# A change to a kernel

A Trainium2 kernel in Tile. Each change is traced through the code before it is run; then its result is given, and at the end why.

## The inputs

From the reference program:

~~~python
D_MODEL = 1024
BATCH = 1
SEQ = 1024
DEPTH = 1
DEC_BATCH = 8
DEC_SEQ = 1
PAST_LEN = 8192
PAGE_SIZE = 128
N_HEADS = 8
HEAD_DIM_K = 128
HEAD_DIM_V = 128
QK_DIM = N_HEADS * HEAD_DIM_K
V_DIM = N_HEADS * HEAD_DIM_V
QKV_DIM = 2 * QK_DIM + V_DIM
SHORT_CONV = 4
CHUNK = 64
CONF_DIM = D_MODEL // 2
CONF_CONV = 31
D_FF = 2816
FFN_CONV = 3
IN_COLS = QKV_DIM + V_DIM + 2 * N_HEADS + 2 * CONF_DIM + 2 * D_MODEL
NORM_EPS = 1e-6
kernel_name = "hybrid_gated_deltanet_conformer_convffn_step"
_first_inputs = setup_inputs
_narrow_inputs = setup_inputs
~~~

The reference program's inputs, by name, type and shape:

~~~text
x_prompt: float32 [1, 1024, 1024]
x_sample: float32 [8, 1, 1024]
state_delta: float32 [1, 8, 8, 128, 128]
state_qkv_conv: float32 [1, 8, 3, 3072]
state_conf_conv: float32 [1, 8, 30, 512]
state_ffn_conv: float32 [1, 8, 2, 5632]
norm_mix_w: float32 [1, 1024]
w_in: float32 [1, 1024, 7184]
conv_qkv_w: float32 [1, 4, 3072]
a_log: float32 [1, 8]
dt_bias: float32 [1, 8]
delta_norm_w: float32 [1, 128]
w_o_delta: float32 [1, 1024, 1024]
conf_conv_w: float32 [1, 31, 512]
conf_conv_b: float32 [1, 512]
conf_ln_w: float32 [1, 512]
conf_ln_b: float32 [1, 512]
w_o_conf: float32 [1, 512, 1024]
w_out: float32 [1, 1024, 1024]
norm_ffn_w: float32 [1, 1024]
w_up: float32 [1, 1024, 5632]
ffn_conv_w: float32 [1, 3, 5632]
ffn_conv_b: float32 [1, 5632]
w_down: float32 [1, 2816, 1024]
norm_final_w: float32 [1024]
~~~

## The kernel

This version passes the check below. Parts that the changes do not touch are left out, as marked.

~~~python
from contextlib import ExitStack
import numpy as np
import concourse.bass as bass
import concourse.tile as tile
from concourse import mybir
F32 = mybir.dt.float32
F32R = mybir.dt.float32r
I32 = mybir.dt.int32
AF = mybir.ActivationFunctionType
ALU = mybir.AluOpType
PSUM = bass.MemoryType.PSUM
DRAM = bass.MemoryType.DRAM
P = 128
D = 1024
KT = D // P
T = 1024
NB = 8
NT = T + NB
TH = 344
NTH = 3
NH = 8
NC = T // P
HB = 32
CONF = 512
CI = CONF // P
CW = 31
SC = 4
FF = 2816
NF = FF // P
FW = 3
EPS = 1e-6
Q = NT // 4
HB2 = 2 * Q
KH = KT // 2
FH = NF // 2
MAGIC = 1597463007.0
ZP = 3
QS = float(P) ** -0.5
C_ID = 0
C_TRI = 128
C_X0 = 256
C_MEAN = C_X0 + 256
C_N = C_MEAN + 128
C_MID = C_N
C_SUF = C_MID + 128
C_ALL = C_SUF + 128
IN_SHAPES = dict(
# ... lines 48 to 54 left out
OUT_SHAPES = dict(
# ... lines 56 to 58 left out
def body(tc, I, O):
    nc = tc.nc
    top = ExitStack()
    R = dict(reuse_waits="tile")
    def mul(out, a, b):
        nc.vector.tensor_tensor(out=out, in0=a, in1=b, op=ALU.mult)
    def add(out, a, b):
        nc.vector.tensor_tensor(out=out, in0=a, in1=b, op=ALU.add)
    def sub(out, a, b):
        nc.vector.tensor_tensor(out=out, in0=a, in1=b, op=ALU.subtract)
    def stt(out, a, s, b, op0, op1):
        nc.vector.scalar_tensor_tensor(out=out, in0=a, scalar=s, in1=b, op0=op0, op1=op1)
    def split(hi, lo, x):
        nc.scalar.copy(hi, x)
        sub(lo, x, hi.bitcast(F32))
    with top:
        top.enter_context(tc.manual_schedule(engines={mybir.EngineType.PE}))
        dram = top.enter_context(tc.tile_pool(name="dram", bufs=1, space=DRAM))
        cp = top.enter_context(tc.tile_pool(name="const", bufs=1, side="left", **R))
        wst, ast, mst = ExitStack(), ExitStack(), ExitStack()
        wp = wst.enter_context(tc.tile_pool(name="wp", bufs=2, side="left", **R))
        ap = ast.enter_context(tc.tile_pool(name="act", bufs=1, side="left", **R))
        mmp = mst.enter_context(tc.tile_pool(name="mmp", bufs=2, space=PSUM, **R))
        const = cp.tile([P, C_N], F32, name="const")
        ident = const[:, C_ID:C_ID + P]
        ones = cp.tile([P, P], F32, name="ones")
# ... lines 85 to 88 left out
        nrm = cp.tile([P, 3, KT], F32, name="nrm")
        th = [(t * TH, TH, TH if t < 2 else T - 2 * TH) for t in range(NTH)]
        def rsqrt(out, x, pool, shape, iters=3):
            t = pool.tile(shape, F32, tag="rs_t", name="rs_t")
            nc.vector.tensor_scalar(out=out.bitcast(I32), in0=x.bitcast(I32), scalar1=-0.5, scalar2=MAGIC,
                                    op0=ALU.mult, op1=ALU.add)
            for _ in range(iters):
                mul(t, out, out)
                stt(t, t, -0.5, x, ALU.mult, ALU.mult)
                stt(out, t, 1.5, out, ALU.add, ALU.mult)
# ... lines 99 to 114 left out
        def load_w(src, pool, htag="whi", ltag="wlo", bufs=3):
            kt = src.shape[1]
            hi = pool.tile([P, kt, P], F32R, tag=htag, name="whi", bufs=bufs)
            lo = pool.tile([P, kt, P], F32R, tag=ltag, name="wlo", bufs=bufs)
            return split_w(src, hi, lo)
        def split_w(src, hi, lo):
            kt = src.shape[1]
            for k in range(0, kt, 4):
                raw = wp.tile([P, 4, P], F32, tag="wraw", name="wraw")
                nc.sync.dma_start(raw, src[:, k:k + 4, :])
                nc.scalar.copy(hi[:, k:k + 4], raw)
                weng["e"].tensor_tensor(out=lo[:, k:k + 4], in0=raw, in1=hi[:, k:k + 4].bitcast(F32), op=ALU.subtract)
            return hi, lo
        def next_w():
            while wstate["i"] < wstate["n"] and len(wstate["ready"]) < 3:
                wstate["ready"].append(load_w(wlist[wstate["i"]], wp))
                wstate["i"] += 1
            return wstate["ready"].pop(0)
        bg = []
        def tick():
            for job in list(bg):
                if job["wait"] > 1:
                    job["wait"] -= 1
                    continue
                try:
                    job["wait"] = int(2 * (next(job["gen"]) or 1))
                except StopIteration:
                    job["done"] = True
                    bg.remove(job)
        def spawn(gen, wait=1):
            job = dict(gen=gen, wait=wait, done=False)
            bg.append(job)
            return job
        def finish(job):
            while not job["done"]:
                tick()
        def gemm(ps, w, rhs, kt, sel=None):
# ... lines 152 to 164 left out
        def mmtile():
            return mmp.tile([P, TH], F32, tag="mm", name="mm")
        cst = ExitStack()
        cf = cst.enter_context(tc.tile_pool(name="conf", bufs=1, side="left", **R))
        hhi = [ap.tile([P, KT, TH], F32R, tag=f"ahi{t}", name=f"hhi{t}") for t in range(NTH)]
        hlo = [ap.tile([P, KT, TH], F32R, tag=f"alo{t}", name=f"hlo{t}") for t in range(NTH)]
        def hrhs(t):
            return (lambda k: hhi[t][:, k, :]), (lambda k: hlo[t][:, k, :])
        def col_rsqrt_g(pool, ps1, ps2, acc, w, scale, wait=4, urgent=False):
# ... lines 174 to 176 left out
            r = pool.tile([P, nj], F32, tag="nrm_r", name="nrm_r", bufs=2)
            x = pool.tile([P, nj], F32, tag="nrm_x", name="nrm_x", bufs=2)
# ... lines 179 to 195 left out
        cqw = cp.tile([P, NH, 3, SC], F32, name="cqw")
        ccw = cp.tile([P, CI, CW], F32, name="ccw")
        ccv = cp.tile([P, 3, CI], F32, name="ccv")
        dnw = cp.tile([P, 1], F32, name="dnw")
        bab = cp.tile([16, 1], F32, name="bab")
        alog = cp.tile([P, NH], F32, name="alog")
        d_gc = dram.tile([2, NH * NC, P], F32, name="d_gc")
        d_dec = dram.tile([2, NB, NH], F32, name="d_dec")
        d_og = dram.tile([NH, P, T], F32, name="d_og")
        d_c = dram.tile([CI, P, T], F32, name="d_c")
        d_ga = dram.tile([KT, P, NT], F32, name="d_ga")
        d_gb = dram.tile([KT, P, NT], F32, name="d_gb")
        d_ch = dram.tile([CI, P, NT], F32, name="d_ch")
        d_vn = dram.tile([NH, NB, P], F32, name="d_vn")
        d_x1 = dram.tile([KT, P, NT], F32, name="d_x1")
        d_y = dram.tile([NF, P, NT], F32, name="d_y")
        hs = ExitStack()
        dp = hs.enter_context(tc.tile_pool(name="dp", bufs=1, side="right", **R))
        zdec = dp.tile([P, NH, NB], F32, name="zdec")
        cdec = dp.tile([P, CI, NB], F32, name="cdec")
        bdec = dp.tile([P, NB, NH], F32, name="bdec")
        adec = dp.tile([P, NB, NH], F32, name="adec")
        od = dp.tile([P, NH, NB], F32, name="od")
        ogd = dp.tile([P, NH, NB], F32, name="ogd")
        sgp = hs.enter_context(tc.tile_pool(name="sgp", bufs=4, side="right", **R))
        hstk = ExitStack()
        flags = dict()
        Xs = []
        hp = hstk.enter_context(tc.tile_pool(name="hp", bufs=1, side="right", **R))
        pst = hs.enter_context(tc.tile_pool(name="pst", bufs=3, space=PSUM, **R))
        psc = hs.enter_context(tc.tile_pool(name="psc", bufs=1, space=PSUM, **R))
        qpo = hp.tile([P, 24, SC - 1], F32, name="qpo")
        cpo = cf.tile([P, CI, CW - 1], F32, name="cpo")
        tt = hp.tile([P, NC, P], F32, name="tt")
        nc.gpsimd.memset(tt, 0.0)
        def trp():
            return pst.tile([P, 512], F32, tag="tr", name="tr")
        def load_x(t, between={}):
            t0 = t * TH
            slots = ((hp, "vs", 1), (hp, "am", 2), (hp, "vb", 1), (hp, "oo", 1)), \
                ((hp, "vT", 1), (hp, "ab", 1), (hp, "gr", 1), (hp, "Sb", 1)), \
                ((hp, "zT", 1), (hp, "am", 2), (hp, "pt", 2), (hp, "kt", 1))
            xs_ = [p.tile([P, 2, TH], F32, tag=g, name="xt", bufs=b) for p, g, b in slots[t]]
            for k in range(0, KT, 2):
                nc.sync.dma_start(xs_[k // 2], I["xT"][k:k + 2, :, t0:t0 + TH].rearrange("k p t -> p k t"))
                if k in between:
                    between[k]()
            return [xs_[k // 2][:, k % 2, :] for k in range(KT)]
        def apply1(t, xk, rb, pk=()):
            for k in range(KT):
                stt(xk[k], xk[k], nrm[:, 0, k:k + 1], rb, ALU.mult, ALU.mult)
                nc.scalar.copy(hhi[t][:, k, :], xk[k])
            for k in range(KT):
                ins = (nc.gpsimd if k in pk else nc.vector).tensor_tensor(
                    out=hlo[t][:, k, :], in0=xk[k], in1=hhi[t][:, k, :].bitcast(F32), op=ALU.subtract)
            return ins
        last = {}
        def norm1(t, xk, acc, wait):
            if wait:
                yield wait
            rb = yield from col_rsqrt_g(hp, trp, trp, acc, TH, 1.0 / D, 4, True)
            last[t] = apply1(t, xk, rb, () if t == 1 else (2, 4, 6))
        w0, w1, w2 = [[wp.tile([P, KT, P], F32R, tag=g, name=g, bufs=3) for g in ("whi", "wlo")] for _ in range(3)]
        raw0 = [wp.tile([P, 4, P], F32, tag="wraw", name="wraw") for _ in range(2)]
        raw1 = cf.tile([P, KT, P], F32, tag="cacc", name="raw1")
        raw2 = hp.tile([P, KT, P], F32, tag="kT", name="raw2", bufs=2)
        acc1, acc2 = [hp.tile([P, 2, TH], F32, tag="kT", name="accs", bufs=2)[:, i, :] for i in range(2)]
        acc0 = hp.tile([P, TH], F32, tag="xs", name="acc0")
        sqt = [hp.tile([P, TH], F32, tag="raw", name="sq", bufs=2) for _ in range(2)]
        qs = [hp.tile([P, 2, TH], F32, tag="qT", name="sq", bufs=2) for _ in range(2)]
        sqt += [qs[0][:, 0, :], qs[0][:, 1, :], qs[1][:, 0, :]]
        acc1b = qs[1][:, 1, :]
        def raw_load(i):
            return lambda: nc.sync.dma_start(raw0[i], wlist[0][:, 4 * i:4 * i + 4, :])
        def sq_add(acc, x, first, eng=nc.gpsimd):
            if first:
                nc.scalar.activation(acc, x, AF.Square)
                return
            sq = sqt.pop(0)
            sqt.append(sq)
            nc.scalar.activation(sq, x, AF.Square)
            eng.tensor_tensor(out=acc, in0=acc, in1=sq, op=ALU.add)
        def split_h(w, raw, i):
            split(w[0][:, 4 * i:4 * i + 4], w[1][:, 4 * i:4 * i + 4], raw)
        with tc.manual_schedule(engines={mybir.EngineType.DVE, mybir.EngineType.Activation}):
            dmy = hp.tile([P, 1], F32, tag="fx", name="dmy")
# ... lines 282 to 311 left out
        NG = NH * NC
        bcol = hp.tile([P, NH, NC], F32, name="bcol")
        gcc = hp.tile([P, NH, NC], F32, name="gcc")
        gam = hp.tile([P, NH, NC], F32, name="gam")
        eg = hp.tile([P, NH, NC], F32, name="eg")
        gl = hp.tile([P, NH, NC], F32, name="gl")
        def tiles3(todo):
            for t in range(NTH):
                for w, ev in todo:
                    ps = mmtile()
                    gemm(ps, w, hrhs(t), KT)
                    ev(t, ps, *th[t])
        def first_tiles(evs):
            rb0 = hp.tile([P, TH], F32, tag="zs", name="rb0")
            ws = []
            nj = {}
            def norm0():
                rb = yield from col_rsqrt_g(hp, trp, trp, acc0, TH, 1.0 / D, 4, True)
                nc.scalar.copy(rb0, rb)
            def renorm0():
                yield 6
                with tc.issue_after(last[2].ins):
                    apply1(0, x0, rb0, (2, 4, 6))
# ... lines 335 to 374 left out
        def beta_alpha(bas):
            scr = hp.tile([P, T], F32, tag="vs", name="scr")
            used = dict(n=0)
            cum = hp.tile([P, 2, P], F32, tag="kt", name="cum")
            nc.sync.dma_start(cum.rearrange("p a b -> p (a b)"), I["const"][:, C_N:C_ALL])
            mid, suf = cum[:, 0], cum[:, 1]
            def carve(*sh):
                n = int(np.prod(sh))
                o, used["n"] = used["n"], used["n"] + n
                v = scr[:, o:o + n]
                return v.rearrange("p (c e) -> p c e", e=sh[-1]) if len(sh) > 1 else v
# ... lines 386 to 443 left out
        def qkv_tile(h, j, dst, sq):
            w = cqw[:, h, j, :]
            raws = []
            def ev(t, ps, t0, n, npr):
                raw = hp.tile([P, SC - 1 + TH], F32, tag="raw", name="raw", bufs=2)
# ... lines 449 to 463 left out
        def z_tile(h, dst):
            def ev(t, ps, t0, n, npr):
                nc.scalar.activation(dst[:, t0:t0 + npr], ps[:, 0:npr], AF.Silu)
                if t == 2:
                    nc.scalar.activation(zdec[:, h, :], ps[:, npr:n], AF.Silu)
            tiles3([(next_w(), ev)])
        def glu_tiles(i):
            u = cf.tile([P, CW - 1 + T], F32, tag="u", name="u")
            stc = cf.tile([P, NB, CW], F32, tag="stc", name="stc")
# ... lines 473 to 475 left out
            def ev_b(t, ps, t0, n, npr, rb=None):
                sbs[t] = cf.tile([P, TH], F32, tag="sb", name="sb")
                if rb is not None:
                    mul(sbs[t], ps, rb)
                    ps = sbs[t]
                nc.scalar.activation(sbs[t], ps, AF.Tanh, scale=0.5)
                if rb is None:
                    nc.gpsimd.tensor_scalar(out=sbs[t], in0=sbs[t], scalar1=0.5, scalar2=0.5, op0=ALU.mult, op1=ALU.add)
            def ev_a(t, ps, t0, n, npr, rb=None):
                if rb is not None:
                    stt(sbs[t], sbs[t], 1.0, rb, ALU.add, ALU.mult)
                    stt(u[:, CW - 1 + t0:CW - 1 + t0 + npr], ps[:, 0:npr], 0.5, sbs[t][:, 0:npr], ALU.mult, ALU.mult)
                    return
                mul(u[:, CW - 1 + t0:CW - 1 + t0 + npr], ps[:, 0:npr], sbs[t][:, 0:npr])
                if t == 2:
                    mul(stc[:, :, CW - 1], ps[:, npr:n], sbs[t][:, npr:n])
# ... lines 492 to 497 left out
        def conf_conv(i, u, stc):
            nc.sync.dma_start(O["cs"][i], stc)
            acc = cf.tile([P, T], F32, tag="cacc", name="cacc")
# ... lines 501 to 511 left out
        CP = NT // 4
        def conf_norm():
            for q in range(4):
                t0 = q * CP
                c = cf.tile([P, CI, CP], F32, tag="u", name="c")
                scr = cf.tile([P, 3, CP], F32, tag="cacc", name="cscr")
# ... lines 518 to 540 left out
        def gate_ev(dst):
            def ev(t, ps, t0, n, npr):
                sg = sgp.tile([P, TH], F32, tag="sg", name="sg")
                nc.scalar.activation(sg, ps, AF.Tanh, scale=0.5)
                nc.scalar.dma_start(dst[:, t0:t0 + n], sg)
            return ev
        def gate(dst):
            tiles3([(next_w(), gate_ev(dst))])
        cs = [slice(c * P, (c + 1) * P) for c in range(NC)]
        def flip(src):
            ty = hp.tile([P, T], F32, tag="ty", name="ty")
            d_t = dram.tile([P, T], F32, tag="d_t", name="d_t", bufs=2)
            nc.vector.transpose(out=ty, in_=src.rearrange("p (c b r) -> p b c r", b=4, r=HB))
            nc.gpsimd.dma_start(d_t, ty)
            tv = hp.tile([P, T], F32, tag="ty", name="tv")
            dv = d_t.rearrange("(a r) (b x) -> b r a x", r=HB, b=4)
            for b in range(4):
                nc.gpsimd.dma_start(tv[HB * b:HB * (b + 1)].rearrange("p (a x) -> p a x", a=4), dv[b])
            return tv.rearrange("p (a c s) -> p c a s", a=4, c=NC)
        def turn(src):
            for half in range(2):
                g = trp()
                gv = g.rearrange("p (c i) -> p c i", i=P)
                for i in range(4):
                    nc.tensor.transpose(gv[:, i, :], src[:, cs[half * 4 + i]], ident)
                yield half, gv
        def sumsq(src, ss, h):
            if h in (0, NH - 1):
                for half, gv in turn(src):
                    for i in range(4):
                        c = half * 4 + i
                        jk = hp.tile([P, P], F32, tag="jk", name="jk")
# ... lines 573 to 577 left out
            for c in range(NC):
                jk = hp.tile([P, P], F32, tag="jk", name="jk")
                nc.scalar.activation(jk.rearrange("p (a s) -> p a s", a=4), tv[:, c], AF.Square,
                                     accum_out=ss[:, c:c + 1])
        def delta_a(X):
# ... lines 583 to 587 left out
            d_a = dram.tile([4, NC, HB, HB], F32, tag="d_a", name="d_a", bufs=2)
            d_x = dram.tile([HB, 4, NC, HB], F32, tag="d_x", name="d_x", bufs=2)
            gr = hp.tile([P, NC, P], F32, tag="gr", name="gr")
# ... lines 591 to 593 left out
            am = hp.tile([P, NC, P], F32, tag="am", name="am", bufs=2)
# ... lines 595 to 598 left out
            pt = hp.tile([P, NC, P], F32, tag="pt", name="pt", bufs=2)
# ... lines 600 to 603 left out
            ss = hp.tile([P, NC], F32, tag="ss", name="ss")
            for half in range(2):
# ... lines 606 to 610 left out
                for i in range(4):
                    c = half * 4 + i
                    jk = hp.tile([P, P], F32, tag="jk", name="jk")
# ... lines 614 to 617 left out
            rk = hp.tile([P, NC], F32, tag="rk", name="rk")
            sc = hp.tile([P, 4, NC], F32, tag="sc", name="sc", bufs=2)
# ... lines 620 to 633 left out
            ab = hp.tile([P, HB, HB], F32, tag="ab", name="ab")
# ... lines 635 to 637 left out
            xx = hp.tile([P, HB, 8], F32, tag="xx", name="xx")
            nc.gpsimd.tensor_copy(xx.rearrange("p i s -> p (i s)"), X0c)
            yield 4
            tmp = hp.tile([P, HB, 8], F32, tag="xt", name="xt")
# ... lines 642 to 648 left out
            xr = hp.tile([P, 8, HB], F32, tag="xt", name="xr")
# ... lines 650 to 652 left out
            dt = hp.tile([P, NC, HB], F32, tag="dt", name="dt")
# ... lines 654 to 658 left out
        def delta_q(X):
# ... lines 660 to 664 left out
            gr2 = hp.tile([P, NC, P], F32, tag="gr", name="gr2")
# ... lines 666 to 676 left out
            ss = hp.tile([P, NC], F32, tag="ss", name="ss")
# ... lines 678 to 681 left out
        def delta_b(X):
# ... lines 683 to 687 left out
            kt = hp.tile([P, NC, P], F32, tag="kt", name="kt")
            vs = hp.tile([P, NC, P], F32, tag="vs", name="vs")
# ... lines 690 to 712 left out
            zs = hp.tile([P, NC, HB], F32, tag="zs", name="zs")
            xs = hp.tile([P, NC, HB], F32, tag="xs", name="xs")
# ... lines 715 to 722 left out
            yield 2
            tp_ = trp()
            tv = tp_[:, 0:256].rearrange("p (c i) -> p c i", i=HB)
            for c in range(NC):
                for e in ev:
                    nc.tensor.matmul(tv[e, c, :], xs[e, c, :], zs[e, c, :], start=True, stop=True)
            with tc.high_priority():
                for e, o in zip(ev, odd):
                    nc.scalar.copy(tt[e, :, o], tv[e])
            yield 2
            t1p = trp()
            t1v = t1p.rearrange("p (c i) -> p c i", i=64)
            z2p = trp()
            z2v = z2p.rearrange("p (c i) -> p c i", i=64)
            for c in range(NC):
                nc.tensor.transpose(t1v[0:64, c, :], tt[0:64, c, 0:64], ident[0:64, 0:64])
            for c in range(NC):
                nc.tensor.matmul(z2v[0:64, c, :], am[64:128, c, 0:64], tt[64:128, c, 64:128], start=True, stop=True)
            t1 = hp.tile([64, NC, 64], F32, tag="zs", name="t1")
            z2 = hp.tile([64, NC, 64], F32, tag="xs", name="z2")
            with tc.high_priority():
                nc.scalar.copy(t1, t1v[0:64])
                nc.scalar.activation(z2, z2v[0:64], AF.Copy, scale=-1.0)
            yield 2
            t2p = trp()
            t2v = t2p.rearrange("p (c i) -> p c i", i=64)
            for c in range(NC):
                nc.tensor.matmul(t2v[0:64, c, :], t1[:, c, :], z2[:, c, :], start=True, stop=True)
            with tc.high_priority():
                nc.scalar.copy(tt[0:64, :, 64:128], t2v[0:64])
            X["merged"] = True
            yield 2
            while h > 0 and not Xs[h - 1].get("free"):
                yield
            S = None
            oo = hp.tile([P, NC, P], F32, tag="oo", name="oo")
            ms = hp.tile([P, NC], F32, tag="ms", name="ms", bufs=2)
            for c in range(NC):
                if c > 0:
                    pk = psc.tile([P, P], F32, tag="ch", name="pk")
                    nc.tensor.matmul(pk, kT[:, cs[c]], S, start=True, stop=True)
                    with tc.high_priority():
                        stt(vs[:, c, :], pk, nc1g[:, c:c + 1], vs[:, c, :], ALU.mult, ALU.add)
                    yield 1.5
                pv = psc.tile([P, P], F32, tag="ch", name="pv")
                nc.tensor.matmul(pv, tt[:, c, :], vs[:, c, :], start=True, stop=True)
                vn = hp.tile([P, P], F32, tag="vn", name="vn", bufs=2)
                with tc.high_priority():
                    nc.scalar.copy(vn, pv)
                po = psc.tile([P, P], F32, tag="o", name="po")
                if c > 0:
                    nc.tensor.matmul(po, qT[:, cs[c]], S, start=True, stop=False)
                yield 1
                psS = psc.tile([P, P], F32, tag="S", name="psS")
                nc.tensor.matmul(psS, kt[:, c, :], vn, start=True, stop=True)
                Sn = hp.tile([P, P], F32, tag="S", name="S", bufs=2)
                with tc.high_priority():
                    if c > 0:
                        stt(Sn, S, gl[:, h, c:c + 1], psS, ALU.mult, ALU.add)
                    else:
                        nc.vector.tensor_copy(Sn, psS)
                nc.tensor.matmul(po, pt[:, c, :], vn, start=c == 0, stop=True)
                S = Sn
                nc.scalar.activation(oo[:, c, :], po, AF.Square, accum_out=ms[:, c:c + 1])
                nc.scalar.copy(oo[:, c, :], po)
                yield 1.5 if c else 2
            nc.sync.dma_start(O["dp"][:, h, :], S)
            X.update(oo=oo, ms=ms, chained=True)
            X["fin"] = spawn(delta_c(X))
        def delta_c(X):
            h, oo, ms, rqs = X["h"], X["oo"], X["ms"], X["sc"][3]
            while h == NH - 1 and oglo[h] is None:
                yield
            f = hp.tile([P, NC], F32, tag="f", name="f", bufs=2)
            x = hp.tile([P, NC], F32, tag="fx", name="fx")
            stt(x, ms, 1.0 / P, rqs, ALU.mult, ALU.add)
            rsqrt(f, x, hp, [P, NC])
            yield 6
            while "zT" not in X:
                yield
            zT = X["zT"]
# ... lines 804 to 806 left out
            if 0 < h < NH - 1:
# ... lines 808 to 810 left out
                yield 4
                zv = zT.rearrange("p (c b r) -> p b c r", b=4, r=HB)
                for b in range(4):
                    stt(zv[:, b], tv[:, :, b], dnw, zv[:, b], ALU.mult, ALU.mult)
# ... lines 815 to 818 left out
            for qr in range(4):
                g = trp()[:, 0:256]
                gv = g.rearrange("p (c i) -> p c i", i=P)
                for i in range(2):
                    c = qr * 2 + i
                    nc.tensor.transpose(gv[:, i, :], oo[:, c, :], ident)
                og = oo[:, 2 * qr:2 * qr + 2, :].rearrange("p c i -> p (c i)")
                sl = slice(256 * qr, 256 * qr + 256)
                stt(og, g, dnw, zT[:, sl], ALU.mult, ALU.mult)
                if h == NH - 1:
# ... lines 829 to 833 left out
        def decode(h, sq_):
            nc.sync.dma_start(O["qs"][h], sq_)
            Sb = hp.tile([P, NB, P], F32, tag="Sb", name="Sb")
            nc.sync.dma_start(Sb, I["sdel"][h])
            qd = hp.tile([P, 3, NB], F32, tag="qd", name="qd")
            pr = hp.tile([P, 3, NB, SC], F32, tag="prd", name="prd")
            for j in range(3):
                mul(pr[:, j], sq_[:, j], cqw[:, h, j, :].unsqueeze(1).to_broadcast([P, NB, SC]))
            nc.vector.tensor_reduce(out=qd, in_=pr, op=ALU.add, axis=mybir.AxisListType.X)
            nc.scalar.activation(qd, qd, AF.Silu)
            kq = hp.tile([P, 2, NB], F32, tag="kq", name="kq")
            s2 = hp.tile([P, 2, NB], F32, tag="s2", name="s2")
            r = hp.tile([P, 16], F32, tag="rd", name="rd")
            nc.scalar.activation(s2, qd[:, 0:2, :], AF.Square)
            yield 8
            ps = trp()
            nc.tensor.matmul(ps[:, 0:16], ones, s2.rearrange("p a b -> p (a b)"), start=True, stop=True)
            x = hp.tile([P, 16], F32, tag="xd", name="xd")
            nc.vector.tensor_scalar(out=x, in0=ps[:, 0:16], scalar1=EPS, scalar2=None, op0=ALU.add)
            rsqrt(r, x, hp, [P, 16])
            mul(kq[:, 0], qd[:, 1, :], r[:, NB:16])
            stt(kq[:, 1], qd[:, 0, :], QS, r[:, 0:NB], ALU.mult, ALU.mult)
            dk = hp.tile([P, NB], F32, tag="dk", name="dk")
            mul(dk, kq[:, 0], kq[:, 1])
            yield 10
            ps = trp()
            nc.tensor.matmul(ps[:, 0:NB], ones, dk, start=True, stop=True)
            up = ps[:, 16:32].rearrange("p (b j) -> p b j", j=2)
            for b in range(NB):
                yield
                nc.tensor.matmul(up[:, b, :], Sb[:, b, :], kq[:, :, b], start=True, stop=True)
            vn = hp.tile([P, NB], F32, tag="vnd", name="vnd")
            t2 = hp.tile([P, NB], F32, tag="t2d", name="t2d")
            mul(vn, up[:, :, 0], adec[:, :, h])
            sub(vn, qd[:, 2, :], vn)
            mul(vn, vn, bdec[:, :, h])
            mul(t2, up[:, :, 1], adec[:, :, h])
            mul(od[:, h, :], ps[:, 0:NB], vn)
            add(od[:, h, :], od[:, h, :], t2)
            yield 4
            vp = trp()
            nc.tensor.transpose(vp[0:NB, 0:P], vn, ident)
            vr = hp.tile([NB, P], F32, tag="ol", name="vr")
            nc.scalar.copy(vr, vp[0:NB, 0:P])
            nc.sync.dma_start(d_vn[h], vr)
            vb = hp.tile([P, NB, P], F32, tag="vb", name="vb")
            nc.sync.dma_start(vb.rearrange("p h v -> p (h v)"),
                              d_vn[h].rearrange("h v -> (h v)").unsqueeze(0).broadcast_to([P, NB * P]))
            yield 14
            for b in range(NB):
                yield
                nc.scalar.activation(vb[:, b, :], vb[:, b, :], AF.Copy, scale=kq[:, 0, b:b + 1])
                stt(Sb[:, b, :], Sb[:, b, :], adec[:, b, h:h + 1], vb[:, b, :], ALU.mult, ALU.add)
            nc.sync.dma_start(O["ds"][h], Sb)
            Xs[h]["dec"] = True
        def decode_end():
            X = Xs[NH - 1]
            while not ("dec" in X and "merged" in X and "zd" in X):
                yield
            so = hp.tile([P, NH, NB], F32, tag="xx", name="so")
            nc.scalar.activation(so, od, AF.Square)
            yield 3
            ps3 = trp()
            nc.tensor.matmul(ps3[:, 0:64], ones, so.rearrange("p a b -> p (a b)"), start=True, stop=True)
            x2 = hp.tile([P, 64], F32, tag="xt", name="x2")
            r2 = hp.tile([P, NH, NB], F32, tag="dt", name="r2")
            nc.vector.tensor_scalar(out=x2, in0=ps3[:, 0:64], scalar1=1.0 / P, scalar2=EPS, op0=ALU.mult, op1=ALU.add)
            rsqrt(r2.rearrange("p a b -> p (a b)"), x2, hp, [P, 64])
            mul(od, od, r2)
            stt(ogd, od, dnw, zdec, ALU.mult, ALU.mult)
            flags["ogd"] = True
        oghi, oglo = [None] * NH, [None] * NH
        def og_split(h):
            for o in (0, 512):
                v = oglo[h][:, o:o + 512]
                nc.scalar.copy(oghi[h][:, o:o + 512], v.bitcast(F32))
                sub(v, v.bitcast(F32), oghi[h][:, o:o + 512].bitcast(F32))
        def og_load():
            slots = (("Sb", "vb"), ("kT", "am"), ("qT", "pt"), ("gr", "ab"), ("am", "vT"), ("kt", "vs"), ("tt", "kT"),
                     ("qT", "pt"))
            X, W = Xs[NH - 1], Xs[NH - 2]
            ready = (lambda: "dec" in X, lambda: "chained" in W, lambda: "chained" in W,
                     lambda: "qdone" in X and "dt" in X, lambda: "merged" in X) + (lambda: "chained" in X,) * 3
            for h in range(NH):
                while not ready[h]():
                    yield
                for i, og in enumerate((oghi, oglo)):
                    g = slots[h][i]
                    og[h] = hp.tile([P, NT], F32R, tag=g, name="og", bufs=dict(kT=2, qT=2, pt=2, am=2).get(g, 1))
# ... lines 923 to 925 left out
                if h > 0:
                    og_split(h - 1)
            while "ogd" not in flags:
                yield
            for h in range(NH):
# ... lines 931 to 933 left out
        def chain_b():
            for h in range(NH):
                while len(Xs) <= h:
                    yield
                yield from delta_b(Xs[h])
        def wait_x(h, key):
            while h >= 0 and key not in Xs[h]:
                tick()
        gdst = [d[m] for d in (d_ga, d_gb) for m in range(KT)]
        def z_next(h):
            wait_x(h - 1, "done")
            zT = hp.tile([P, T], F32, tag="zT", name="zT")
            z_tile(h, zT)
            Xs[h]["zT"] = zT
        conv = None
        bas = hp.tile([16, NT], F32, tag="pt", name="bas", bufs=2)
        def ev_ba(t, ps, t0, n, npr, rb=None):
            d, src = bas[:, t0:t0 + n], ps[0:16, :]
            if rb is not None:
                mul(d, src, rb[0:16])
                src = d
            nc.scalar.activation(d, src, AF.Identity, bias=bab)
            if t == NTH - 1:
                jb.append(spawn(beta_alpha(bas)))
        for h in range(NH):
# ... lines 959 to 970 left out
            sq_ = hp.tile([P, 3, NB, SC], F32, tag="stq", name="stq", bufs=2)
            nc.sync.dma_start(sq_, I["sqkv"][h])
            wait_x(h - 2, "chained")
            kT = hp.tile([P, T], F32, tag="kT", name="kT", bufs=2)
            qkv_tile(h, 1, kT, sq_)
            X = dict(h=h, kT=kT)
            ja = spawn(delta_a(X))
            wait_x(h - 2, "chained")
            qT = hp.tile([P, T], F32, tag="qT", name="qT", bufs=2)
# ... lines 980 to 982 left out
            vT = hp.tile([P, T], F32, tag="vT", name="vT")
            qkv_tile(h, 2, vT, sq_)
            X["vT"] = vT
            spawn(delta_q(X))
            Xs.append(X)
            spawn(decode(h, sq_))
        nc.sync.dma_start(O["qp"], qpo)
# ... lines 990 to 993 left out
        def conf_tail():
            while not conv["done"]:
                yield
            yield from conf_norm()
# ... lines 998 to 1006 left out
        def mview(i, b, k, sl):
            return mt[i, b][k // 2][:, k % 2, sl]
        c0st = ExitStack()
        chi, clo = [None] * NTH, [None] * NTH
        def split_c(t):
            for k in range(CI):
                split(chi[t][k], clo[t][k], clo[t][k].bitcast(F32))
        def load_c0():
            pool = c0st.enter_context(tc.tile_pool(name="c0", bufs=1, side="left", **R))
            for v, nm in ((chi, "chi"), (clo, "clo")):
                ct = pool.tile([P, CI, TH], F32R, name=nm)
                v[0] = [ct[:, k, :] for k in range(CI)]
            nc.sync.dma_start(ct.bitcast(F32), d_ch[:, :, 0:TH].rearrange("i p t -> p i t"))
            split_c(0)
        def load_c(t):
            for v, og in ((chi, oghi), (clo, oglo)):
                v[t] = [og[k][:, 0:TH] for k in range(CI * (t - 1), CI * t)]
            for k in range(CI):
                nc.sync.dma_start(clo[t][k].bitcast(F32), d_ch[k, :, t * TH:(t + 1) * TH])
        for m in range(KT):
            w = next_w()
            for t, (t0, n, npr) in enumerate(th):
                sa = sgp.tile([P, TH], F32, tag="sg", name="sga")
# ... lines 1030 to 1039 left out
            if m == KT - 2:
# ... lines 1041 to 1043 left out
                mp1 = wst.enter_context(tc.tile_pool(name="mrg1", bufs=1, side="left", **R))
                mp0 = m0st.enter_context(tc.tile_pool(name="mrg0", bufs=1, side="left", **R))
                for i, v in ((0, "h"), (1, "l")):
                    mt[i, 1] = [mp1.tile([P, 2, HB2], F32R, tag=f"m{v}{k}", name=f"m{v}1") for k in range(KH)]
                    mt[i, 0] = [mp0.tile([P, 2, HB2], F32R, tag=f"m{v}{k}", name=f"m{v}0") for k in range(KH)]
                load_c0()
        sas = (("raw", 2), ("zs", 1), ("raw", 2), ("xs", 1))
        for m in range(KT):
            w = next_w()
            for t, (t0, n, npr) in enumerate(th):
                sg = sgp.tile([P, TH], F32, tag="sg", name="sgb")
                nc.sync.dma_start(sg, d_gb[m, :, t0:t0 + TH])
                g, bufs = sas[(NTH * m + t) % 4]
                sa = hp.tile([P, TH], F32, tag=g, name="sa", bufs=bufs)
# ... lines 1058 to 1074 left out
        tp0 = fst.enter_context(tc.tile_pool(name="tp0", bufs=1, side="right", **R))
        tmpp = fst.enter_context(tc.tile_pool(name="tmpp", bufs=1, side="right", **R))
        xp1 = nst.enter_context(tc.tile_pool(name="xp1", bufs=1, side="right", **R))
        nsp = nst.enter_context(tc.tile_pool(name="nsp", bufs=1, side="right", **R))
        xst = ExitStack()
        xp0 = xst.enter_context(tc.tile_pool(name="xp0", bufs=1, side="right", **R))
        pwst = ExitStack()
        pw = pwst.enter_context(tc.tile_pool(name="pw", bufs=3, space=PSUM, **R))
        psn2 = pst2.enter_context(tc.tile_pool(name="psn2", bufs=1, space=PSUM, **R))
        xpool = [xp0, xp1]
        ORD = (("a11", "b11"), ("s2", "t2"), ("a12", "b21"), ("s3", "t3"), ("s1", "t1"), ("a22", "t4"), ("s4", "n22"))
        mk = {}
        def slot(b, v, nm, n, w, name):
            if b == 0:
                return tp0.tile([P, n, w], F32R, tag=f"{v}_{nm}", name=name)
            i = [o for _, o in ORD].index(nm)
            if i < 3:
                return wp.tile([P, n, w], F32R, tag="whi" if v == "h" else "wlo", name=name, bufs=3)
            return mp1.tile([P, n, w], F32R, tag=f"m{v}{i - 3}", name=name)
        That, Tlot = [{}, {}], [{}, {}]
        X = [None] * 2
        nacc = {}
        def norm_ps():
            v = psn2.tile([P, 2, 512], F32, tag="nrm", name="nrm_b").rearrange("p a b -> p (a b)")
            return (lambda: v[:, 640:645]), (lambda: v)
        def sq_acc(pool, t, src, m, w):
            if m == 0:
                nacc[t] = pool.tile([P, w], F32, tag="nacc", name="nacc", bufs=1)
                nc.scalar.activation(nacc[t], src, AF.Square)
            else:
                sq = pool.tile([P, w], F32, tag="nsq", name="nsq", bufs=2)
                nc.scalar.activation(sq, src, AF.Square)
                add(nacc[t], nacc[t], sq)
        def combos(b, apply):
            x = X[b]
            def put(nm, k2, hi_src, scale, lo_fn):
                if k2 == 0:
                    That[b][nm] = slot(b, "h", nm, KH, Q, f"h_{nm}")
                    Tlot[b][nm] = slot(b, "l", nm, KH, Q, f"l_{nm}")
                h, l = [v[b][nm][:, 2 * k2:2 * k2 + 2, :] for v in (That, Tlot)]
                if scale is None:
                    nc.scalar.copy(h, hi_src)
                    sub(l, hi_src, h.bitcast(F32))
                else:
                    nc.scalar.activation(h, hi_src, AF.Copy, scale=scale)
                    stt(l, hi_src, scale, h.bitcast(F32), ALU.mult, ALU.subtract)
# ... lines 1121 to 1130 left out
            for k2 in range(2):
                apply((KH + 2 * k2, KH + 2 * k2 + 1))
                sub(q[0, 0, k2], q[0, 1, k2], q[0, 0, k2])
                t2.append(tmpp.tile([P, 2, Q], F32, tag="ttmp", name="t2", bufs=2))
# ... lines 1135 to 1152 left out
        def norm2(b):
            yield 3
            p1, p2 = norm_ps()
            rb = yield from col_rsqrt_g(nsp, p1, p2, nacc[b], HB2, 1.0 / D)
            def apply(ks):
                for k in ks:
                    stt(X[b][:, k, :], X[b][:, k, :], nrm[:, 1, k:k + 1], rb, ALU.mult, ALU.mult)
            yield from combos(b, apply)
        wo = {}
        def load_wo(i):
            if i < 2 * KT:
                wo[i] = load_w(I["wout"][i % KT], wp)
# ... lines 1165 to 1170 left out
        def raw_tile(n, name):
            rawn["i"] += 1
            if rawn["i"] % 5 < 2:
                return wp.tile([P, n, P], F32, tag="wraw", name=name)
            return up_.tile([P, n, P], F32, tag="raw", name=name, bufs=3)
        def get_raw(f):
            if f > NF:
                return
            for nm, i, h in (("a11", 1, 0), ("a21", 0, 0), ("a22", 0, 1), ("a12", 1, 1)):
                r = raw_tile(KH, "raw")
                nc.sync.dma_start(r, I["wup"][2 * (f % NF) + i][:, KH * h:KH * h + KH, :])
                raws[f, nm] = r
        def get_sum(f, nm):
            if (f, nm) not in sums:
                s_ = up_.tile([P, KH, P], F32, tag=nm, name=nm, bufs=1)
                x, y = dict(s1=("a21", "a22"), s3=("a11", "a21"), s2=("s1", "a11"), s4=("s2", "a12"))[nm]
                add(s_, (raws.get((f, x)) if x[0] == "a" else sums[f, x]), raws[f, y])
                sums[f, nm] = s_
            return sums[f, nm]
        def get_wq(f, j):
# ... lines 1191 to 1199 left out
            h = up_.tile([P, KH, P], F32R, tag="uhi", name="uhi", bufs=7)
            l = up_.tile([P, KH, P], F32R, tag="ulo", name="ulo", bufs=7)
# ... lines 1202 to 1205 left out
        for b in range(2):
            X[b] = xpool[b].tile([P, KT, HB2], F32, name=f"x{b}")
            for m in range(KT):
# ... lines 1209 to 1220 left out
                ps = pw.tile([P, 2, 512], F32, tag="mm", name="mm")
# ... lines 1222 to 1229 left out
                if b == 1 and m == KT - 5:
                    finish(n2j[0])
                    xst.close()
                    up_ = ust.enter_context(tc.tile_pool(name="upw", bufs=1, side="left", **R))
# ... lines 1234 to 1237 left out
        def prod(f, j, z, bs, start, stop):
            wh, wl = wq[f, j]
            nm = ORD[j][1]
            for b in bs:
                n = 0
                for k in range(KH):
                    for w, r in ((wh, That), (wl, That), (wh, Tlot)):
                        nc.tensor.matmul(z[:, b, 0:Q], w[:, k, :], r[b][nm][:, k, :], start=start and n == 0,
                                         stop=n == 3 * KH - 1, skip_group_check=True)
                        n += 1
                        if n % 4 == 0:
                            tick()
        get_raw(1)
        pt_ = tmpp
        def small(f):
            return [pt_.tile([P, 2, Q], F32, tag=g, name=g, bufs=1) for g in ("p1s", "u2", "u3")]
        alt = dict(i=0, pool=None)
        def ptile():
            alt["i"] += 1
            if alt["pool"] is not None and alt["i"] % 4 == 0:
                return alt["pool"].tile([P, 2, 512], F32, tag="mm", name="mm")
            return pw.tile([P, 2, 512], F32, tag="mm", name="mm")
        fp_ = None
        def views(raw):
            return raw[:, FW - 1:FW - 1 + NT].rearrange("p (b h c) -> p b h c", b=2, h=2)
        class Tile_:
            pass
        def begin(f):
            u = Tile_()
            u.f, u.x, u.y, u.z, u.o = f, ptile(), ptile(), ptile(), 0
            u.p1s, u.u2, u.u3 = small(f)
            return u
        def outs(u):
            u.rg = fp_.tile([P, FW - 1 + NT], F32, tag="rg", name="rg")
            u.rv = fp_.tile([P, FW - 1 + NT], F32, tag="rv", name="rv")
            nc.gpsimd.memset(u.rg[:, 0:FW - 1], 0.0)
            nc.gpsimd.memset(u.rv[:, 0:FW - 1], 0.0)
            u.vg, u.vv = views(u.rg), views(u.rv)
        halo = {}
        def outs_half(u, b):
            for i, v, w in ((0, "rg", "vg"), (1, "rv", "vv")):
                r = tmpp.tile([P, FW - 1 + HB2], F32, tag=f"{v}h", name=v)
                if b == 0:
                    nc.gpsimd.memset(r[:, 0:FW - 1], 0.0)
                    halo[i] = tmpp.tile([P, FW - 1], F32, tag=f"halo{i}", name="halo")
                else:
                    nc.gpsimd.tensor_copy(r[:, 0:FW - 1], halo[i])
                setattr(u, v, r)
                setattr(u, w, r[:, FW - 1:].rearrange("p (b h c) -> p b h c", b=1, h=2))
            u.o = -b
        def e_p1(u, so, s):
            nc.scalar.copy(u.p1s[:, s, :], u.x[:, s, 0:Q])
        def e_u2(u, so, s):
            sub(u.u2[:, s, :], u.y[:, s, 0:Q], u.p1s[:, s, :])
        def e_c11(u, so, s):
            nc.scalar.copy(u.vv[:, so, 0, :], u.x[:, s, 0:Q])
        def e_u3(u, so, s):
            sub(u.u3[:, s, :], u.y[:, s, 0:Q], u.p1s[:, s, :])
        def e_c22(u, so, s):
            add(u.vg[:, so, 1, :], u.z[:, s, 0:Q], u.u3[:, s, :])
        def e_c21(u, so, s):
            sub(u.vg[:, so, 0, :], u.y[:, s, 0:Q], u.p1s[:, s, :])
        def e_c12(u, so, s):
            stt(u.vv[:, so, 1, :], u.z[:, s, 0:Q], -1.0, u.u2[:, s, :], ALU.mult, ALU.subtract)
        EV = (e_p1, e_u2, e_c11, e_u3, e_c22, e_c21, e_c12)
        DST = ("x", "y", "x", "y", "z", "y", "z")
        FIRST = (True, True, False, False, True, False, False)
        LAST = (False, False, True, False, False, True, True)
        def stage(u, j, bs, ev=True):
            prod(u.f, j, getattr(u, DST[j]), bs, FIRST[j], LAST[j])
            if ev:
                with tc.high_priority():
                    EV[j](u, slice(u.o + bs[0], u.o + bs[-1] + 1), slice(bs[0], bs[-1] + 1))
        def taps(i, raw, acc, n, last=True):
            nc.scalar.activation(acc, raw[:, FW - 1:FW - 1 + n], AF.Identity, bias=cfb[:, i:i + 1], scale=cfw[:, i, 2:3])
            for j in (1, 0):
                stt(acc, raw[:, j:j + n], cfw[:, i, j:j + 1], acc, ALU.mult, ALU.add)
            if last:
                nc.gpsimd.tensor_copy(fpo[:, i, :], raw[:, n:n + FW - 1])
                nc.scalar.copy(stf[:, i, :, FW - 1], raw[:, FW - 1 + n:FW - 1 + n + NB])
            else:
                nc.gpsimd.tensor_copy(halo[i], raw[:, n:n + FW - 1])
        def activate(u, t0=0, t1=T):
            f, n = u.f % NF, t1 - t0
            ag = fp_.tile([P, NT], F32, tag="ag", name="ag")[:, 0:n]
            av = fp_.tile([P, NT], F32, tag="av", name="av", bufs=2)[:, 0:n]
            taps(2 * f, u.rg, ag, n, t1 == T)
            nc.scalar.activation(ag, ag, AF.Silu)
            taps(2 * f + 1, u.rv, av, n, t1 == T)
            mul(av, av, ag)
            nc.sync.dma_start(d_y[f, :, t0:t1], av)
# ... lines 1329 to 1345 left out
        alt["pool"] = pwst.enter_context(tc.tile_pool(name="pw2", bufs=1, space=PSUM, **R))
        alt["i"] = 3
        fp_ = fst.enter_context(tc.tile_pool(name="ffn", bufs=1, side="right", **R))
        stf = fp_.tile([P, 2 * NF, NB, FW], F32, name="stf")
        cfw = fp_.tile([P, 2 * NF, FW], F32, name="cfw")
        cfb = fp_.tile([P, 2 * NF], F32, name="cfb")
        fpo = fp_.tile([P, 2 * NF, FW - 1], F32, name="fpo")
# ... lines 1353 to 1366 left out
        slots = [(b, nm) for b in range(2) for _, nm in ORD]
        yt, wdt = {}, {}
        def load_y(t, c):
            b, nm = slots[(8 * t + c) % 14]
            n = min(3, NF - 3 * c)
            yh, yl = slot(b, "h", nm, n, TH, "yh"), slot(b, "l", nm, n, TH, "yl")
            raw = yl.bitcast(F32)
            nc.sync.dma_start(raw, d_y[3 * c:3 * c + n, :, t * TH:(t + 1) * TH].rearrange("f p t -> p f t"))
            nc.scalar.copy(yh, raw)
            sub(yl, raw, yh.bitcast(F32))
            yt[t, c] = (yh, yl)
        LAG = 3
# ... lines 1379 to 1386 left out
        def load_d():
            if not wseq:
                return
            t, m, c = wseq.pop(0)
            n = min(KH, NF - KH * c)
            raw = raw_tile(n, "draw")
            nc.sync.dma_start(raw, I["wdn"][m][:, KH * c:KH * c + n, :])
            wh = up_.tile([P, n, P], F32R, tag="uhi", name="wdh", bufs=7)
            wl = up_.tile([P, n, P], F32R, tag="ulo", name="wdl", bufs=7)
            split(wh, wl, raw)
            wdt[t, m, c] = (wh, wl)
# ... lines 1398 to 1415 left out
        def decode():
            nc.sync.dma_start(O["fp"], fpo)
            nc.sync.dma_start(O["fs"], stf)
            pr = fp_.tile([P, 2 * NF, NB, FW], F32, tag="rg", name="fpr")
            mul(pr, stf, cfw.unsqueeze(2).to_broadcast([P, 2 * NF, NB, FW]))
            dacc = fp_.tile([P, 2 * NF, NB], F32, tag="ag", name="dacc")
            nc.vector.tensor_reduce(out=dacc, in_=pr, op=ALU.add, axis=mybir.AxisListType.X)
            add(dacc, dacc, cfb.unsqueeze(2).to_broadcast([P, 2 * NF, NB]))
            dv = dacc.rearrange("p (f g) b -> p f g b", g=2)
            yd = fp_.tile([P, NF, NB], F32, tag="rv", name="yd")
            nc.scalar.activation(yd, dv[:, :, 0, :], AF.Silu)
            mul(yd, yd, dv[:, :, 1, :])
            nc.sync.dma_start(d_y[:, :, T:NT].rearrange("f p b -> p f b"), yd)
        pwst.close()
        mm2 = fst.enter_context(tc.tile_pool(name="mm2", bufs=6, space=PSUM, **R))
        psn3 = fst.enter_context(tc.tile_pool(name="psn3", bufs=1, space=PSUM, **R))
        XN = (("av", 2), ("av", 2), ("ag", 1), ("rv", 1), ("rg", 1))
        xn = {}
        def xn_(t, m):
            i = 3 * t + m // 3
            if (t, m // 3) not in xn:
                tag, bufs = XN[i % 5]
                xn[t, m // 3] = fp_.tile([P, 3, TH], F32, tag=tag, name="xn", bufs=bufs)
            return xn[t, m // 3][:, m % 3, :]
        def sq_acc2(t, src, m):
            if m == 0:
                nacc[t] = tmpp.tile([P, TH], F32, tag="p1s", name="nacc", bufs=1)
                nc.scalar.activation(nacc[t], src, AF.Square)
            else:
                sq = tmpp.tile([P, TH], F32, tag=("u2", "u3")[m % 2], name="nsq", bufs=1)
                nc.scalar.activation(sq, src, AF.Square)
                add(nacc[t], nacc[t], sq)
        def final(t):
            t0, n, _ = th[t]
            yield 1
            v = psn3.tile([P, 2, 512], F32, tag="nrm", name="nrm_b")
            rb = yield from col_rsqrt_g(tmpp, lambda: v[:, 1, 0:3], lambda: v[:, 0, :], nacc[t], TH, 1.0 / D, 2)
            for m in range(KT):
                stt(xn_(t, m), xn_(t, m), nrm[:, 2, m:m + 1], rb, ALU.mult, ALU.mult)
                nc.sync.dma_start(O["y"][m, :, t0:t0 + n], xn_(t, m))
                if t < 2:
                    yield 0.5
        chain, fj = {}, None
        for i, (t, m, h) in enumerate(seq):
            t0 = t * TH
            if h == 0:
                chain[t, m] = mm2.tile([P, TH], F32, tag="mm", name="mm")
            if h == 1:
                xs = tmpp.tile([P, TH], F32, tag="ttmp", name="xs", bufs=2)
# ... lines 1465 to 1517 left out
    def tiles(w):
        k, m = w.shape
        return np.ascontiguousarray(w.reshape(k // P, P, m // P, P).transpose(2, 1, 0, 3))
    def chan(v):
        return np.moveaxis(v.reshape(v.shape[:-1] + (-1, P)), -1, 0)
# ... lines 1523 to 1525 left out
    up = a["w_up"][0].reshape(D, 2, NF, P).transpose(0, 2, 1, 3).reshape(D, 2 * FF)
    def pair(v):
        return v.reshape(v.shape[:-1] + (2, NF, P)).swapaxes(-3, -2).reshape(v.shape)
    def pad(v):
        return np.concatenate([v, np.zeros(v.shape[:-1] + (1,), np.float32)], -1)
# ... lines 1531 to 1553 left out
    def rows(v):
        return np.moveaxis(v, 0, -1)
    def unpair(v):
        return v.reshape(v.shape[:-1] + (NF, 2, P)).swapaxes(-3, -2).reshape(v.shape)
    def pstate(v):
        x = v.transpose(2, 1, 0)
        return x.reshape(1, 1, x.shape[0], -1)
    def sstate(v):
        x = v[:, :, :, 1:].transpose(2, 3, 1, 0)
        return x.reshape(1, x.shape[0], x.shape[1], -1)
# ... lines 1564 to 1574 left out
def kernel(**inputs):
    import concourse.bacc as _bacc
    from concourse.bass_utils import run_bass_kernel_spmd as _run
    arrays = _layout(inputs)
    nc = _bacc.Bacc("TRN2", target_bir_lowering=False, num_devices=1)
    ins = {k: nc.dram_tensor("in_" + k, a.shape, F32, kind="ExternalInput").ap() for k, a in arrays.items()}
    outs = {k: nc.dram_tensor("out_" + k, s, F32, kind="ExternalOutput").ap() for k, s in OUT_SHAPES.items()}
    with tile.TileContext(nc) as tc:
        body(tc, ins, outs)
    r = _run(nc, [{"in_" + k: a for k, a in arrays.items()}], core_ids=[0])
    return _unlayout({k: r.results[0]["out_" + k] for k in OUT_SHAPES})
~~~

## The check

Each version is built for the chip and then run in the instruction-level simulator with its race detector on. The run must end, and the outputs must be finite and agree with the reference within bounds. A version can fail by a data race, a semaphore race, a deadlock, NaN or inf, wrong values, a read of memory that it has not written, or a refusal by the build. The simulator fills memory that was never written with NaN and refuses most reads of bytes that still belong to an earlier tile. Tile gives a tile its slot at its first write; tiles of one tag take their slots in the order in which the code first writes them, while other ready work may be reordered; a deadlock over slots is found when the kernel is built.

## Change 1, to the kernel above

~~~diff
--- before.py
+++ after.py
@@ -841,34 +841,46 @@
                 mul(pr[:, j], sq_[:, j], cqw[:, h, j, :].unsqueeze(1).to_broadcast([P, NB, SC]))
             nc.vector.tensor_reduce(out=qd, in_=pr, op=ALU.add, axis=mybir.AxisListType.X)
             nc.scalar.activation(qd, qd, AF.Silu)
-            kq = hp.tile([P, 2, NB], F32, tag="kq", name="kq")
-            s2 = hp.tile([P, 2, NB], F32, tag="s2", name="s2")
+            kw = hp.tile([P, 4, P], F32, tag="vb", name="kw")
+            kqz = kw[:, 0:2].rearrange("p a (b j) -> p (a b) j", j=HB)
+            nc.gpsimd.memset(kw[:, 0:2], 0.0)
+            kq = kqz.rearrange("p b j -> p j b")
+            s2 = hp.tile([P, 3, NB], F32, tag="s2", name="s2")
             r = hp.tile([P, 16], F32, tag="rd", name="rd")
-            nc.scalar.activation(s2, qd[:, 0:2, :], AF.Square)
+            nc.scalar.activation(s2[:, 0:2], qd[:, 0:2, :], AF.Square)
+            mul(s2[:, 2], qd[:, 0, :], qd[:, 1, :])
             yield 8
             ps = trp()
-            nc.tensor.matmul(ps[:, 0:16], ones, s2.rearrange("p a b -> p (a b)"), start=True, stop=True)
+            nc.tensor.matmul(ps[:, 0:24], ones, s2.rearrange("p a b -> p (a b)"), start=True, stop=True)
             x = hp.tile([P, 16], F32, tag="xd", name="xd")
             nc.vector.tensor_scalar(out=x, in0=ps[:, 0:16], scalar1=EPS, scalar2=None, op0=ALU.add)
             rsqrt(r, x, hp, [P, 16])
             mul(kq[:, 0], qd[:, 1, :], r[:, NB:16])
             stt(kq[:, 1], qd[:, 0, :], QS, r[:, 0:NB], ALU.mult, ALU.mult)
             dk = hp.tile([P, NB], F32, tag="dk", name="dk")
-            mul(dk, kq[:, 0], kq[:, 1])
+            mul(dk, r[:, NB:16], r[:, 0:NB])
+            stt(dk, ps[:, 16:24], QS, dk, ALU.mult, ALU.mult)
             yield 10
             ps = trp()
-            nc.tensor.matmul(ps[:, 0:NB], ones, dk, start=True, stop=True)
-            up = ps[:, 16:32].rearrange("p (b j) -> p b j", j=2)
+            uv = ps[:, 0:2 * P].rearrange("p (a v) -> p a v", v=P)
             for b in range(NB):
-                yield
-                nc.tensor.matmul(up[:, b, :], Sb[:, b, :], kq[:, :, b], start=True, stop=True)
+                g = slice(HB * (b % 4), HB * (b % 4) + HB)
+                nc.tensor.matmul(uv[g, b // 4, :], kqz[:, b, :], Sb[:, b, :], start=True, stop=True,
+                                 skip_group_check=True)
+            us = kw[:, 2:4]
+            nc.scalar.copy(us, uv)
+            yield 4
+            ps = trp()
+            for a in range(2):
+                nc.tensor.matmul(ps[:, 8 * a:8 * a + 8], us[:, a, :], ident.rearrange("p (g x) -> p g x", x=HB)[:, :, 0:2], start=True, stop=True)
+            up = ps[:, 0:16].rearrange("p (b j) -> p b j", j=2)
             vn = hp.tile([P, NB], F32, tag="vnd", name="vnd")
             t2 = hp.tile([P, NB], F32, tag="t2d", name="t2d")
             mul(vn, up[:, :, 0], adec[:, :, h])
             sub(vn, qd[:, 2, :], vn)
             mul(vn, vn, bdec[:, :, h])
             mul(t2, up[:, :, 1], adec[:, :, h])
-            mul(od[:, h, :], ps[:, 0:NB], vn)
+            mul(od[:, h, :], dk, vn)
             add(od[:, h, :], od[:, h, :], t2)
             yield 4
             vp = trp()
~~~

### Trace

1. The diff is one hunk inside the delta `decode(h, sq_)`, in these parts:
 - `kq` (own tag "kq") is replaced by a view of a new tile `kw` [P, 4, P] with tag "vb" in `hp` (bufs=1). `kw[:, 0:2]` is zeroed by GpSimd, `kqz` is [P, 8, 32], and `kq` is [P, 32, 8].
 - `s2` grows to [P, 3, NB], with plane 2 = q·k unnormalised. The `ones` matmul widens to `ps[:, 0:24]`.
 - `dk` is now formed on VectorE from `r` and `ps[:, 16:24]`.
 - The per-batch matmuls swap operands and write `uv[g, b // 4, :]` in a "tr" tile. `us = kw[:, 2:4]` receives them.
 - A third `trp()` holds two selection matmuls, and `up` is read from it.
 - `od` uses `dk` in place of `ps[:, 0:NB]`.

2. Shapes of `kw`. It is 4·128·4 = 2048 bytes per partition. The tile `vb` of the same tag is 8·128·4 = 4096 bytes, and `og` on that tag is 1032·4 = 4128 bytes, so the slot does not grow. `kw[:, 0:2]` is 256 elements; `"p a (b j) -> p (a b) j", j=32` gives 8 blocks of 32, block n at element 32n. `kq[:, 0]` is elements 0, 32, …, 224, and `kq[:, 1]` is 1, 33, …, 225. The memset covers all 256 under the name `kw` before any read, so columns 2..31 of each block hold 0.

3. `s2` and `dk`. Planes 0:2 are written by the Square, plane 2 by `mul(s2[:, 2], qd[:, 0, :], qd[:, 1, :])`; all 24 columns are written before the matmul. `ps[:, 16:24]` is Σ q·k on every partition. Before, the value was Σ (k·rk)(q·QS·rq), and `r` comes from a `ones` matmul, so it is equal across partitions. The new `dk` = (Σ q·k · QS)·(rk·rq) is the same quantity. The `stt` has one PSUM input and one SBUF input, which respects the limit of one PSUM tensor input in the Trainium skill's page "PSUM — Partial Sum Buffer". Both reads of this `ps` precede `yield 10`.

4. The batch matmuls by hand. `lhsT = kqz[:, b, :]` is K=128, M=32; `rhs = Sb[:, b, :]` has N=128.
 - b=0: partitions 0:32, columns 0:128.
 - b=3: partitions 96:128, columns 0:128.
 - b=4: partitions 0:32, columns 128:256.
 - b=7: partitions 96:128, columns 128:256.
 Do b=0 and b=4 spoil each other in one bank and quadrant? Each is `start=True, stop=True`; the second start clears written-bits, not data, and nothing accumulates afterwards, so b=0's result stays. Start partitions are 0, 32, 64, 96, column tiles with all 128 rows, so no two row tiles share the bank. All of 128 × 256 is written before `nc.scalar.copy(us, uv)`, and that copy comes before `yield 4`.

5. The selection matmuls. `us[:, a, :]` is [K=128, M=128] with row 32g+j holding batch 4a+g, component j. The moving operand picks identity columns 32g+x for x in 0:2, 8 columns ordered (g, x). Output column 8a+2g+j on partition v is `us[32g+j, a, v]` = Σₖ kq[k, j, 4a+g]·Sb[k, 4a+g, v]. With b = 4a+g that column is 2b+j, which is the layout of `up`. Rows with j ≥ 2 are finite zeros, so no NaN enters the contraction. a=0 writes columns 0:8, a=1 writes 8:16, each a complete group. The strided steps of 32 elements stay inside the row of `const`. The values agree with the old `up`.

6. PSUM slots. `pst` has bufs=3 on tag "tr". Each of the new `trp()` tiles has its last reader before the next yield, apart from none held over. The old code held a tile across eight yields; the new code holds less, so no slot cycle arises here.

7. The tag "vb" has one slot. Its tiles in code order within one head are now `kw`, then `vb = hp.tile([P, NB, P], F32, tag="vb", name="vb")`. The first write of `vb` is the broadcast DMA from `d_vn[h]`. It gets the slot only when `kw` is released, which needs every access to `kw` to be finished. Which is the last access to `kw`? The reads of `us` in step 5 are early, but `kq` is now a view of `kw`, and the unchanged loop reads it:
 `nc.scalar.activation(vb[:, b, :], vb[:, b, :], AF.Copy, scale=kq[:, 0, b:b + 1])`
 For b=0 this reads `kw` element 0 as its scale; for b=7, element 224. The same instruction reads `vb[:, b, :]`.

8. The chain for h=0, b=0:
 - the activation needs `vb` filled by the DMA;
 - the DMA is the first write of `vb` and needs the only "vb" slot;
 - the slot is freed by the release of `kw`;
 - the release of `kw` waits for the eight activations, b=0 among them.
 Does any line break the cycle? `kw` is declared with no `bufs`, `vb` likewise, and `hp` is `bufs=1`; `og_load` gives "vb" the default 1 as well, since the tag is absent from `dict(kT=2, qT=2, pt=2, am=2)`. No copy of `kq[:, 0]` is made into another tile, and the old "kq" tile is gone. One instruction needs both tiles live at once in one slot, so no order of instructions satisfies it. This is a deadlock over slots, and such a deadlock is found when the kernel is built.

9. Remaining users of the tag. The `xt` tile in `load_x(0)` on "vb" holds part of `x0`, last read in `apply1`; the memset of `kw` for h=0 waits for that release, and those readers do not depend on `decode`. Across heads, `decode(h + 1)` could write its `kw` before `vb` of head h, but `Sb` (one slot) already spans the whole of `decode`. Either way the cycle in step 8 stands within one head. The spawn pacing lies partly in lines left out and is not relied on.

10. New GpSimd memset and neighbours. It writes SBUF only, and its readers are VectorE writes to `kq` and TensorE reads, all tracked as accesses of `kw`. The removed per-batch `yield` carried no semaphore wait, only trace interleaving.

11. Weighing. The arithmetic of steps 3 to 5 matches the old result. The slot cycle of step 8 is certain on every schedule and appears at head 0. A builder refusal of the output at partition 96 or the strided moving operand is conceivable, but the printed lines show no rule broken. The forecast is a deadlock reported at build: `vb` waits for the slot of `kw`, whose last readers need `vb`.

Verdict before the run: it deadlocks (chance of passing: 3 in 100).

### Result

The version deadlocked.

~~~text
DeadlockException: Deadlock detected!
Tile nrm_x_11069 (needed by I-11070, InstMemset from kernel.py::179) is waiting for a slot of tag 'nrm_x' (without tag= or offset=, a tile's tag is its name) of pool 'conf' (bufs=2); all of that tag's slots are held by nrm_x_10132, nrm_x_10602.
Tile Sb_2225 (needed by I-2226, InstDMACopy from kernel.py::837) is waiting for a slot of tag 'Sb' (without tag= or offset=, a tile's tag is its name) of pool 'hp' (bufs=1); all of that tag's slots are held by Sb_1181.
Tile u_4699 (needed by I-4702, InstMemset from kernel.py::474) is waiting for a slot of tag 'u' (without tag= or offset=, a tile's tag is its name) of pool 'conf' (bufs=1); all of that tag's slots are held by u_2386.
Tile vb_1691 (needed by I-1692, InstDMACopy from kernel.py::892) is waiting for a slot of tag 'vb' (without tag= or offset=, a tile's tag is its name) of pool 'hp' (bufs=1); all of that tag's slots are held by kw_1190.
Tile stc_4700 (needed by I-4701, InstDMACopy from kernel.py::473) is waiting for a slot of tag 'stc' (without tag= or offset=, a tile's tag is its name) of pool 'conf' (bufs=1); all of that tag's slots are held by stc_2387.
Tile whi_2400 (needed by I-2404, InstTensorCopy from kernel.py::125) is waiting for a slot of tag 'whi' (without tag= or offset=, a tile's tag is its name) of pool 'wp' (bufs=3); all of that tag's slots are held by whi_1821, whi_1978, whi_2390.
Tile wraw_2709 (needed by I-2710, InstDMACopy from kernel.py::124) is waiting for a slot of tag 'wraw' (without tag= or offset=, a tile's tag is its name) of pool 'wp' (bufs=2); all of that tag's slots are held by wraw_2402, wraw_2406.
Tile stq_5270 (needed by I-5271, InstDMACopy from kernel.py::984) is waiting for a slot of tag 'stq' (without tag= or offset=, a tile's tag is its name) of pool 'hp' (bufs=2); all of that tag's slots are held by stq_2860, stq_4086.
[cut]
~~~

## Trying a fix

Steps 7 and 8 found it: `vb_1691` (I-1692, line 892) waits for tag 'vb', bufs=1, held by `kw_1190`, whose late reader is `scale=kq[:, 0, b:b + 1]`. The repair must give that scale its own small tile. The printed message is cut.

~~~diff
--- before.py
+++ after.py
@@ -858,4 +858,6 @@
             mul(kq[:, 0], qd[:, 1, :], r[:, NB:16])
             stt(kq[:, 1], qd[:, 0, :], QS, r[:, 0:NB], ALU.mult, ALU.mult)
+            kn = hp.tile([P, NB], F32, tag="kq", name="kn")
+            nc.vector.tensor_copy(kn, kq[:, 0])
             dk = hp.tile([P, NB], F32, tag="dk", name="dk")
             mul(dk, r[:, NB:16], r[:, 0:NB])
@@ -895,5 +897,5 @@
             for b in range(NB):
                 yield
-                nc.scalar.activation(vb[:, b, :], vb[:, b, :], AF.Copy, scale=kq[:, 0, b:b + 1])
+                nc.scalar.activation(vb[:, b, :], vb[:, b, :], AF.Copy, scale=kn[:, b:b + 1])
                 stt(Sb[:, b, :], Sb[:, b, :], adec[:, b, h:h + 1], vb[:, b, :], ALU.mult, ALU.add)
             nc.sync.dma_start(O["ds"][h], Sb)
~~~

The last reads of `kw` become the selection matmuls, which `vb` follows anyway, so its slot is freed. `kn` takes 32 bytes per partition against 64 for the old `kq`, which offsets the growth of `s2` from 64 to 96. The numbers `vb_1691` and `Sb_2225` put `vb` of head 0 before the next head. Remaining risks are a later head whose `kw` overtakes `vb`, and a fault in the column-tiled matmuls that the deadlock hid. A pass is likely. Chance of passing: 86 in 100.

The patched version passed the check.

The pass confirms that a small copy of the scales frees `kw` in time, and that no second fault in the new matmuls stops the check; the patched version was not run on a chip. The patch cures the fault for one added VectorE copy and keeps the whole change. It sets no wait between heads: a later `kw` overtaking `vb` would have deadlocked the build, so it does not happen in this version, but the printed lines alone do not show this for every head, since part of the spawn pacing is left out. The try said that the repair must give the scale its own tile, which is too strict: a tag of its own for `kw` would also break this cycle, at 2048 more bytes per partition, for which the printed lines do not show whether there is room.

## Why change 1 failed

The rule: two tiles that one instruction touches cannot share a one-slot tag. It follows from the slot count and from a release that needs every access to be finished, those through a view included. Before the change the line was safe because `kq` had its own tag "kq", so the scale and the tile it scales never competed for a slot.

On a chip. The build stops while the instructions are being ordered, so no program exists and nothing reaches a chip.

The trace in hindsight. Steps 7 and 8 decided it and hold. Step 9 needs a correction. It took the one slot of `Sb` as a guard for the order of `kw` across heads, which it is not: the memset of `kw` does not touch `Sb`. A `kw` of head h + 1 written before `vb` of head h would hold the "vb" slot while its matmuls wait for the `Sb` slot, which head h frees only after reading `vb`. The patched version adds no wait against that order and built, so no such deadlock arose with this pacing. Step 9 also placed the last read of `x0` in `apply1` with part of `first_tiles` left out; the message shows that `kw` did get the slot. The doubts of step 11, the output at partition 96 and the strided moving operand, are settled for the build and the simulator, since the patched version keeps those lines.

To carry over. When a change turns a tile into a view of a new tile on a borrowed one-slot tag, list every later access through the old name, unchanged lines included, and check that none needs the next tile of that tag, directly or through other instructions.
